# Two-layer transformer trunk with Strassen FFNs, gated scan/convolution and sink-attention mixers

A Trainium2 kernel in Tile, and a series of changes to it. Each change is traced through the code, then its result is given.

The kernel keeps 640 tokens of width 1024 in the SBUF tile `xt` and passes them through two layers, each an FFN, a mixer and a second FFN, with modulated norms between. TensorE multiplies float32r high and low parts into PSUM banks. The FFN splits its tokens into two halves of 320 and runs seven Strassen jobs per hidden block after the first two, in four parts that each end in `project_out`. ScalarE and VectorE split operands, evacuate PSUM and apply norms, while modulation vectors are computed by `mod_piece` or by fillers placed between jobs. A Python allocator hands out 18 slots and 16 pairs by name, and Tile orders all accesses from the access history of the tiles behind those names.

## The inputs

The reference program's inputs, by name, type and shape:

~~~text
x_prompt: float32 [1, 128, 1024]
x_sample: float32 [1, 512, 1024]
c: float32 [1, 1024]
state_hgrn: float32 [1, 1, 2, 4, 128, 128]
cache_k: float32 [1, 1, 128, 4, 64]
cache_v: float32 [1, 1, 128, 4, 64]
c_ctx: float32 [1024]
w_mod: float32 [2, 1024, 9216]
b_mod: float32 [2, 9216]
norm_g: float32 [2, 3, 1024]
ffn_w_in: float32 [2, 2, 1024, 5632]
ffn_w_out: float32 [2, 2, 2816, 1024]
ev_w_in: float32 [1, 1024, 3584]
ev_w_out: float32 [1, 1024, 1024]
conv_w: float32 [1, 31, 512]
conv_b: float32 [1, 512]
conv_ln_g: float32 [1, 512]
conv_ln_b: float32 [1, 512]
hg_lb_raw: float32 [2, 3, 512]
hg_norm_g: float32 [1, 128]
od_w_in: float32 [1, 1024, 1536]
od_w_out: float32 [1, 1024, 1024]
q_norm_g: float32 [1, 64]
k_norm_g: float32 [1, 64]
sinks: float32 [1, 16]
~~~

## The kernel

This version passes the check below. Parts that the changes do not touch are left out, as marked.

~~~python
import collections
from contextlib import ExitStack
import concourse.bass as bass
import concourse.tile as tile
from concourse import mybir
from concourse._compat import with_exitstack
F32 = mybir.dt.float32
F32R = mybir.dt.float32r
I32 = mybir.dt.int32
U8 = mybir.dt.uint8
AF = mybir.ActivationFunctionType
ALU = mybir.AluOpType
AX = mybir.AxisListType
P = 128
D = 1024
KD = D // P
TP, TS = 128, 512
T = TP + TS
CH = 384
CHUNKS = ((CH, T - CH), (0, CH))
DFF = 2816
HALVES = ((320, 320), (0, 320))
HW = 320
PARTS = ((0, 6), (6, 6), (12, 6), (18, 4))
HEADS = 4
LEVELS = 7
NB = T // P
CONV_W = 31
N_PAIRS, N_SLOTS, N_WIDE = 16, 18, 6
WIDE, WIDE_ROOM = T + 45, 704
AHEAD = 400
FIRST = 100000
PE_TICKS = 0.32
TAILS = {6: (3, 2), 4: (4, 3), 2: (7, 6)}
PLAIN, EARLY, FIRST_TWO = 2, 2, 2
IN_SHARE = 0.4
POST_AHEAD = 200
KEPT = 10
APART = {6: 2, 4: 3, 2: 4}
SKIP = 2
ODD_START = (1, 1, 0, 0)
LAG, GROUPS = 1, (1, 2, 1)
STEP, NORM_STEP = 2800, 3500
SPLIT_AHEAD = 100
EPS = 1e-6
EVEN_ORDER = "b0 a0 a1 q0 s0 c1 g0 q1 d0 s1 c2 g1 c3 n0 q2 d1 s2 v1 g2 q3 d2 s3 g3 x0 e0 m06 d3 m68".split()
NEG = -1.0e30
R_COND, R_BMOD, R_NG, R_CB, R_CG, R_CLB, R_LB, R_HG, R_QK, R_CW = 0, 16, 160, 208, 212, 216, 220, 244, 245, 247
N_ROWS = 371
def segments(c0, n):
    out = []
    if c0 < TP:
        out.append((c0, min(TP, c0 + n) - c0, 0))
    s = max(c0, TP)
    if c0 + n > s:
        out.append((s, c0 + n - s, 1))
    return out
def cut(n):
    return CHUNKS if n % 3 == 1 else HALVES
def blocks(c0, w):
    return [min(t, c0 + w - P) for t in range(c0, c0 + w, P)]
def run(steps):
    for _ in steps:
        pass
class Trunk:
    def __init__(self, ctx, tc, i, o):
        self.tc, self.nc, self.i, self.o = tc, tc.nc, i, o
        pool = lambda name, bufs: ctx.enter_context(tc.tile_pool(name=name, bufs=bufs))
# ... lines 69 to 73 left out
        self.stp.tile([P, 48], F32, name="pad", bufs=1)
# ... lines 75 to 80 left out
        self.psum = ctx.enter_context(tc.tile_pool(name="psum", bufs=1, space=bass.MemoryType.PSUM))
# ... lines 82 to 87 left out
    def pair(self, name, dtype=F32):
        assert name not in self.held, name
        j = self.free_pairs.pop(0)
        self.held[name] = ("pair", j)
        return self.slots.tile([P, 2, T], dtype, tag=f"pair{j}", name=name)
# ... lines 93 to 98 left out
    def slot(self, name, dtype=F32, n=T):
        assert name not in self.held, name
        if n > T:
            j = next(j for j in self.free_slots if j < N_WIDE)
            self.free_slots.remove(j)
            self.held[name] = ("slot", j)
            return self.slots.tile([P, WIDE_ROOM], dtype, tag=f"slot{j}", name=name)[:, :n]
        never = float("inf")
        halves = [x for x in self.halves if x[2] == dtype]
        age = {"half": self.freed["half", halves[0][0], halves[0][1]] if halves else never,
               "slot": self.freed["slot", self.free_slots[0]] if self.free_slots else never,
               "pair": self.freed["pair", self.free_pairs[0]] if self.free_pairs else never}
        order = ("slot", "half", "pair")
        if self.spread_out:
            order = sorted(order, key=age.get) if dtype == F32 else ("slot", "half", "pair")
            if dtype == F32 and len(self.free_slots) <= KEPT:
                order = sorted(("half", "pair"), key=age.get) + ["slot"]
        kind = next(k for k in order if age[k] < never)
        if kind == "slot":
            j = next((j for j in self.free_slots if j >= N_WIDE and not self.spread_out), self.free_slots[0])
            self.free_slots.remove(j)
            self.held[name] = ("slot", j)
            return self.slots.tile([P, WIDE_ROOM if j < N_WIDE else T], dtype, tag=f"slot{j}", name=name)[:, :n]
        if kind == "half":
            half = halves[0]
            self.halves.remove(half)
        else:
            j = self.free_pairs.pop(0)
            t = self.slots.tile([P, 2, T], dtype, tag=f"pair{j}", name=name)
            half = (j, 0, dtype, t)
            self.halves.append((j, 1, dtype, t))
            self.freed["half", j, 1] = self.freed["pair", j]
        self.held[name] = ("half", half)
        return half[3][:, half[1], :n]
    def free(self, *names):
        for name in names:
            kind, j = self.held.pop(name)
            if kind == "two":
                self.free(f"{name}hi", f"{name}lo")
                continue
            if kind == "all":
                self.free(*j)
                continue
            self.clock += 1
            if kind == "half":
                self.halves.append(j)
                self.freed["half", j[0], j[1]] = self.clock
                kind, j = "pair", j[0]
                both = [x for x in self.halves if x[0] == j]
                if len(both) < 2:
                    continue
                self.halves = [x for x in self.halves if x[0] != j]
            self.freed[kind, j] = self.clock
            (self.free_slots if kind == "slot" else self.free_pairs).append(j)
# ... lines 153 to 158 left out
    def ps(self, kind, name):
        ring = self.bank[kind]
        ring.append(ring.pop(0))
        return self.psum.tile([P, 512], F32, tag=f"bank{ring[-1]}", name=name)
    def mm(self, name):
        return self.ps("mm", name)
    def aux(self, name):
        return self.ps("aux", name)
    def fill(self, n=1):
        for _ in range(n):
            if self.fillers:
                self.fillers.pop(0)()
    def plan(self, n, shares):
        total, at, done = sum(shares), 0.0, 0
        self.points = []
        for share in shares:
            at += share
            upto = min(n, int(n * at / total + 0.999))
            self.points.append(upto - done)
            done = upto
    def point(self):
        if self.points:
            self.fill(self.points.pop(0))
    def constants(self):
        nc, c, i = self.nc, self.const, self.i
        self.ident = c.tile([P, P], F32, name="ident")
        nc.sync.dma_start(out=self.ident, in_=i["ident"])
        self.one = c.tile([P, 1], F32, name="one")
        nc.gpsimd.memset(self.one, 1.0)
        self.zero = c.tile([P, 1], F32, name="zero")
        nc.gpsimd.memset(self.zero, 0.0)
        self.eps = c.tile([P, 1], F32, name="eps")
        nc.gpsimd.memset(self.eps, EPS)
        self.eps5 = c.tile([P, 1], F32, name="eps5")
        nc.gpsimd.memset(self.eps5, 1e-5)
        self.ones_d = c.tile([P, 1], F32, name="ones_d")
        nc.gpsimd.memset(self.ones_d, 1.0 / D)
        self.ones_v = c.tile([P, 1], F32, name="ones_v")
        nc.gpsimd.memset(self.ones_v, 1.0 / P)
        self.ones_c = c.tile([P, P], F32, name="ones_c")
        nc.gpsimd.memset(self.ones_c, 1.0 / 512)
        self.bones = c.tile([P, 2], F32, name="bones")
        nc.gpsimd.memset(self.bones, 0.0)
        nc.gpsimd.memset(self.bones[0:64, 0:1], 1.0 / 64)
        nc.gpsimd.memset(self.bones[64:128, 1:2], 1.0 / 64)
        self.vecs = c.tile([P, 3 * P], F32, name="vecs")
        self.cond = c.tile([P, KD, 2], F32, name="cond")
        self.pick = c.tile([P, 33], F32, name="pick")
        self.modv = [c.tile([P, 9, KD, 2], F32, name=f"modv{l}") for l in range(2)]
        self.modA = c.tile([P, 6, KD, 2], F32, name="modA")
        self.modG = c.tile([P, 6, KD, 2], F32, name="modG")
    def vec_block(self, b):
        nc = self.nc
        n = min(P, N_ROWS - b * P)
        vr = self.slot(f"vr{b}", n=P)
        nc.sync.dma_start(out=vr[0:n, :], in_=self.i["vecs"][b * P:b * P + n, :])
        ps = self.aux(f"vps{b}")
        nc.tensor.transpose(ps[:, 0:n], vr[0:n, :], self.ident[0:n, 0:n])
        nc.scalar.copy(out=self.vecs[:, b * P:b * P + n], in_=ps[:, 0:n])
        self.free(f"vr{b}")
    def load_x(self):
        nc, i = self.nc, self.i
        self.xt = self.xp.tile([P, KD, T], F32, name="x")
        self.X = [self.xt[:, k, :] for k in range(KD)]
        rows = []
        for b in range(NB):
            src = i["x_prompt"][0] if b == 0 else i["x_sample"][0, (b - 1) * P:b * P, :]
            halves = []
            for h in range(2):
                r = self.slot(f"xr{b}_{h}", n=512)
                (nc.scalar, nc.sync)[h].dma_start(out=r, in_=src[:, h * 512:(h + 1) * 512])
                halves.append(r)
            rows.append(halves)
        return rows
    def transpose_x(self, rows):
        nc = self.nc
        sums = self.small.tile([P, 16], F32, tag="rs", name="xsum", bufs=4)
        for b in range(NB):
            for h in range(2):
                sq = self.tmp.tile([P, 512], F32, tag="tmp", name="xsq")
                nc.scalar.activation(out=sq, in_=rows[b][h], func=AF.Square,
                                     accum_out=sums[:, h * NB + b:h * NB + b + 1])
                ps = self.mm(f"xps{b}_{h}")
                for j in range(4):
                    nc.tensor.transpose(ps[:, j * P:(j + 1) * P], rows[b][h][:, j * P:(j + 1) * P], self.ident)
                nc.vector.tensor_copy(self.xt[:, h * 4:h * 4 + 4, b * P:(b + 1) * P],
                                      ps.rearrange("p (j t) -> p j t", t=P))
                self.free(f"xr{b}_{h}")
        r = self.small.tile([P, 16], F32, tag="rs", name="r_x", bufs=4)
        r = r[:, 0:NB]
        nc.vector.tensor_tensor(out=r, in0=sums[:, 0:NB], in1=sums[:, NB:2 * NB], op=ALU.add)
        nc.scalar.activation(out=r, in_=r, func=AF.Sqrt, scale=1.0 / D, bias=self.eps)
        nc.vector.reciprocal(out=r, in_=r)
        pb = []
        for c, (c0, w) in enumerate(HALVES):
            pb.append(self.ps("acc", f"nb0_{c}"))
            for b in range(NB):
                t0, t1 = max(b * P, c0), min(b * P + P, c0 + w)
                if t0 < t1:
                    self.spread(r[:, b:b + 1], pb[c][:, t0 - c0:t1 - c0], t0 - b * P)
        return pb
    def conditions(self):
        nc = self.nc
        self.cond32 = self.slot("cond32", n=KD * 32).rearrange("p (k c) -> p k c", c=32)
        nc.gpsimd.memset(self.cond32, 0.0)
        nc.gpsimd.memset(self.pick, 0.0)
        nc.gpsimd.memset(self.pick[:, 1:2], 1.0)
        for c in range(2):
            for out in (self.cond32, self.cond):
                nc.scalar.activation(out=out[:, :, c], in_=self.vecs[:, R_COND + c * KD:R_COND + (c + 1) * KD],
                                     func=AF.Silu)
    def mod_piece(self, l, slot, q):
        nc = self.nc
        ps = self.aux(f"mps{l}_{slot}_{q}")
        for kh in range(2):
            raw = self.load_w(self.i["w_mod"][l, kh * 512:(kh + 1) * 512, slot * D + q * 256:slot * D + (q + 1) * 256],
                              f"wm{l}_{slot}_{q}_{kh}")
            for j in range(4):
                nc.tensor.matmul(ps[32 * j:32 * j + 32, 0:256], lhsT=self.cond32[:, kh * 4 + j, :], rhs=raw[:, j, :],
                                 start=(kh == 0), stop=(kh == 1), tile_position=(0, 32 * j), skip_group_check=True)
        sb = self.tmp.tile([P, 512], F32, tag="tmp", name=f"msb{l}_{slot}_{q}")[:, 0:256]
        nc.scalar.copy(out=sb, in_=ps[:, 0:256])
        for t in range(2):
            nc.tensor.transpose(ps[:, 256 + t * P:256 + (t + 1) * P], sb[:, t * P:(t + 1) * P], self.ident)
        ks = slice(2 * q, 2 * q + 2)
        nc.vector.tensor_reduce(out=self.modv[l][:, slot, ks, :],
                                in_=ps[:, 256:512].rearrange("p (t j c) -> p t c j", j=4, c=32)[:, :, 0:2, :],
                                axis=AX.X, op=ALU.add)
        self.mod_use(l, slot, ks)
    def mod_step(self, l, slot, k):
        nc = self.nc
        if k == 0:
            self.mod_acc[l, slot] = [[self.slot(f"ma{slot}_{c}_{j}", n=512) for j in range(2)] for c in range(2)]
        w = self.load_w(self.i["w_mod"][l, k * P:(k + 1) * P, slot * D:(slot + 1) * D], f"wm{l}_{slot}_{k}")
        for c in range(2):
            for j in range(2):
                acc, part = self.mod_acc[l, slot][c][j], w[:, 0, j * 512:(j + 1) * 512]
                col = self.cond[:, k, c:c + 1]
                if k == 0:
                    nc.vector.tensor_scalar(out=acc, in0=part, scalar1=col, scalar2=None, op0=ALU.mult)
                else:
                    nc.vector.scalar_tensor_tensor(out=acc, in0=part, scalar=col, in1=acc, op0=ALU.mult, op1=ALU.add)
    def mod_sum(self, l, slot):
        nc = self.nc
        ps = self.ps("mod", f"mps{l}_{slot}")
        acc = self.mod_acc.pop((l, slot))
        for c in range(2):
            for j in range(4):
                nc.tensor.matmul(ps[32 * j:32 * j + 32, 0:256], lhsT=self.pick[:, 1 - c:33 - c],
                                 rhs=acc[c][j // 2][:, (j % 2) * 256:(j % 2 + 1) * 256],
                                 start=(c == 0), stop=(c == 1), tile_position=(0, 32 * j), skip_group_check=True)
        self.free(*[f"ma{slot}_{c}_{j}" for c in range(2) for j in range(2)])
        sb = self.tmp.tile([P, 512], F32, tag="tmp", name=f"msb{l}_{slot}")[:, 0:256]
        nc.scalar.copy(out=sb, in_=ps[:, 0:256])
        for t in range(2):
            nc.tensor.transpose(ps[:, 256 + t * P:256 + (t + 1) * P], sb[:, t * P:(t + 1) * P], self.ident)
        src = ps[:, 256:512].rearrange("p (t j c) -> p j t c", j=4, c=32)[:, :, :, 0:2]
        nc.vector.tensor_copy(self.modv[l][:, slot].rearrange("p (j t) c -> p j t c", t=2), src)
        self.mod_use(l, slot, slice(0, KD))
    def mod_use(self, l, slot, ks):
        nc = self.nc
        m = self.modv[l][:, slot, ks, :]
        nk = ks.stop - ks.start
        wide = lambda r: (self.vecs[:, r + ks.start:r + ks.stop].rearrange("p (k o) -> p k o", o=1)
                          .to_broadcast([P, nk, 2]))
        nc.vector.tensor_tensor(out=m, in0=m, in1=wide(R_BMOD + l * 72 + slot * KD), op=ALU.add)
        i, kind = divmod(slot, 3)
        n = l * 3 + i
        if kind == 1:
            nc.vector.scalar_tensor_tensor(out=self.modA[:, n, ks], in0=m, scalar=1.0, in1=wide(R_NG + n * KD),
                                           op0=ALU.add, op1=ALU.mult)
        if kind == 2:
            nc.vector.tensor_scalar(out=self.modG[:, n, ks], in0=m, scalar1=(1.0 if i == 1 else 0.5), scalar2=None,
                                    op0=ALU.mult)
    def mod_slot(self, l, slot):
        return [(lambda k=k: self.mod_step(l, slot, k)) for k in range(KD)] + [lambda: self.mod_sum(l, slot)]
    def square_into(self, k, c0, n, c):
        nc = self.nc
        if k == 0:
            if c == 0:
                self.acc, self.accs = self.slot("acc"), []
            nc.scalar.activation(out=self.acc[:, c0:c0 + n], in_=self.X[0][:, c0:c0 + n], func=AF.Square)
            return
        if k >= KD - self.apart:
            if c == 0:
                self.accs.append(self.slot(f"apart{k}"))
            a = self.accs[k - KD + self.apart]
            nc.scalar.activation(out=a[:, c0:c0 + n], in_=self.X[k][:, c0:c0 + n], func=AF.Square)
            return
        sq = self.tmp.tile([P, 512], F32, tag="tmp", name="sq")
        nc.scalar.activation(out=sq[:, 0:n], in_=self.X[k][:, c0:c0 + n], func=AF.Square)
        nc.gpsimd.tensor_tensor(out=self.acc[:, c0:c0 + n], in0=self.acc[:, c0:c0 + n], in1=sq[:, 0:n], op=ALU.add)
    def rstd(self, sq_tiles, blocks, scale_col, eps, name, eng=None):
        nc = self.nc
        ps = self.aux(f"rs_{name}")
        m = len(blocks)
        for j, t0 in enumerate(blocks):
            for a, (s, s0) in enumerate(sq_tiles):
                nc.tensor.matmul(ps[:, j:j + 1], lhsT=s[:, t0 - s0:t0 - s0 + P], rhs=scale_col,
                                 start=(a == 0), stop=(a == len(sq_tiles) - 1), skip_group_check=True)
        r = self.small.tile([P, 16], F32, tag="rs", name=f"r_{name}", bufs=4)
        if eng:
            nc.scalar.activation(out=r[:, 0:m], in_=ps[:, 0:m], func=AF.Identity, bias=eps)
            self.inv_root(r[:, 0:m], r[:, 0:m], 1.0, name, eng)
        else:
            nc.scalar.activation(out=r[:, 0:m], in_=ps[:, 0:m], func=AF.Sqrt, bias=eps)
            nc.vector.reciprocal(out=r[:, 0:m], in_=r[:, 0:m])
        return r
    def inv_root(self, r, x, scale, name, eng=None):
        nc = self.nc
        eng = eng or nc.gpsimd
        a = self.small.tile([P, 3, 12], F32, tag="root", name=f"root_{name}", bufs=1)[:, :, 0:x.shape[1]]
# ... lines 371 to 386 left out
        tt(t, t, x)
        eng.tensor_scalar(out=u, in0=t, scalar1=0.375 * scale, scalar2=-1.25 * scale, op0=ALU.mult, op1=ALU.add)
        tt(u, u, t)
        add_times(r, u, 1.875 * scale, y)
    def spread(self, col, out, first=0):
        n = out.shape[1]
        if n == P:
            self.nc.tensor.transpose(out, col.to_broadcast([P, P]), self.ident)
        else:
            self.nc.tensor.matmul(out, lhsT=col.to_broadcast([P, P]), rhs=self.ident[:, first:first + n], start=True,
                                  stop=True, skip_group_check=True)
    def norm_stats(self, n, c):
        c0, w = cut(n)[c]
        starts = blocks(c0, w)
        r = self.rstd([(a, 0) for a in (self.acc, *self.accs)], starts, self.ones_d, self.eps, f"n{n}_{c}")
        pb = self.mm(f"nb{n}_{c}")
        done = c0
        for j, t0 in enumerate(starts):
            self.spread(r[:, j:j + 1], pb[:, done - c0:t0 + P - c0], done - t0)
            done = t0 + P
        if c == 1:
            self.free("acc", *[f"apart{k}" for k in range(KD - self.apart, KD)])
        return pb
    def norm_apply(self, n, c, pb, ks):
        nc = self.nc
        c0, w = CHUNKS[c]
        shift = self.modv[n // 3][:, 3 * (n % 3)]
        for k in ks:
            if c == 0:
                self.hhi[k], self.hlo[k] = self.two(f"h{k}", F32R)
            t = self.tmp.tile([P, 512], F32, tag="tmp", name="nt")
            for s0, sn, g in segments(c0, w):
                a = slice(s0 - c0, s0 - c0 + sn)
                b = slice(s0, s0 + sn)
                nc.vector.scalar_tensor_tensor(out=t[:, a], in0=self.X[k][:, b], scalar=self.modA[:, n, k, g:g + 1],
                                               in1=pb[:, a], op0=ALU.mult, op1=ALU.mult)
                nc.scalar.activation(out=self.hhi[k][:, b], in_=t[:, a], func=AF.Identity,
                                     bias=shift[:, k, g:g + 1])
                nc.vector.scalar_tensor_tensor(out=self.hlo[k][:, b], in0=t[:, a], scalar=shift[:, k, g:g + 1],
                                               in1=self.hhi[k][:, b].bitcast(F32), op0=ALU.add, op1=ALU.subtract)
    def norm_chunk(self, n, c):
        self.norm_part(n, c, self.norm_stats(n, c), range(KD))
    def norm_part(self, n, c, pb, ks):
        if n % 3 == 1:
            self.norm_apply(n, c, pb, ks)
        else:
            for q in range(ks.start // 2, ks.stop // 2):
                self.norm_pair(n, c, pb, q)
    def norm_pair(self, n, c, pb, q, ks=(0, 4)):
        nc = self.nc
        t0, w = HALVES[c]
        shift = self.modv[n // 3][:, 3 * (n % 3)]
        if c == 0 and 0 in ks:
            self.full[q] = self.pair(f"hf{q}").rearrange("p d t -> p (d t)")
        f = self.full[q].rearrange("p (c t) -> p c t", t=HW)
        for half in ks:
            k, col = q + half, (((0, 3), (1, 2))[c])[half // 4]
            for s0, sn, g in segments(t0, w):
                a = slice(s0 - t0, s0 - t0 + sn)
                nc.vector.scalar_tensor_tensor(out=f[:, col, a], in0=self.X[k][:, s0:s0 + sn],
                                               scalar=self.modA[:, n, k, g:g + 1], in1=pb[:, a],
                                               op0=ALU.mult, op1=ALU.mult)
                nc.scalar.activation(out=f[:, col, a], in_=f[:, col, a], func=AF.Identity, bias=shift[:, k, g:g + 1])
        if c == 0 and len(ks) == 2:
            self.B["11", q], self.B["21", q] = self.parts("bc", q, f[:, 0:4:3])
            return
        for half in ks:
            nm, col = ((("11", 0), ("21", 3)), (("12", 1), ("22", 2)))[c][half // 4]
            b = self.slot(f"b{nm}_{q}", F32R)
            self.B[nm, q] = b[:, 0:HW], b[:, HW:]
            self.split_x(f[:, col], *self.B[nm, q])
            if nm != "12":
                self.operand.append(f"b{nm}_{q}")
    def parts(self, name, q, src):
        hi, lo = (self.slot(f"{name}{p}{q}", F32R) for p in ("hi", "lo"))
        view = lambda a: a.rearrange("p (c t) -> p c t", t=HW)
        self.split_x(src, view(hi), view(lo))
        self.operand += [f"{name}hi{q}", f"{name}lo{q}"]
        return [(hi[:, c * HW:(c + 1) * HW], lo[:, c * HW:(c + 1) * HW]) for c in range(2)]
    def norm_sums(self, q):
        nc = self.nc
        flat = self.full[q]
        f = flat.rearrange("p (c t) -> p c t", t=HW)
        t = self.slot(f"t13_{q}"), self.slot(f"t24_{q}")
        nc.vector.tensor_tensor(out=t[0], in0=flat[:, HW:3 * HW], in1=flat[:, 0:2 * HW], op=ALU.subtract)
        nc.gpsimd.tensor_tensor(out=t[1][:, 0:HW], in0=t[0][:, HW:], in1=f[:, 0], op=ALU.add)
        nc.gpsimd.tensor_tensor(out=t[1][:, HW:], in0=f[:, 3], in1=t[1][:, 0:HW], op=ALU.subtract)
        view = lambda a: a.rearrange("p (c t) -> p c t", t=HW)
        self.B["T1", q], self.B["T3", q] = self.parts("tc", q, view(t[0]))
        self.B["T2", q], self.B["T4", q] = self.parts("td", q, view(t[1]))
        self.free(f"hf{q}", f"t13_{q}", f"t24_{q}")
    def free_operand(self):
        self.free(*self.operand)
        self.operand = []
    def free_h(self):
        self.free(*[f"h{k}" for k in range(KD)])
    def load_w(self, ap, name):
        nk, w = ap.shape[0] // P, ap.shape[1]
        with self.tc.high_priority(offset=AHEAD):
            raw = self.rawp.tile([P, KD * P], F32, tag="raw", name=f"raw_{name}")[:, 0:nk * w]
            raw = raw.rearrange("p (k m) -> p k m", m=w)
            self.nc.sync.dma_start(out=raw, in_=ap.rearrange("(k p) m -> p k m", p=P))
        return raw
    def split_w(self, raw, name):
        nc = self.nc
        nk, w = raw.shape[1:]
        with self.tc.high_priority(offset=SPLIT_AHEAD):
            hi, lo = (self.wp.tile([P, KD * P], F32R, tag="w", name=f"w{t}_{name}")[:, 0:nk * w]
                      .rearrange("p (k m) -> p k m", m=w) for t in ("hi", "lo"))
            self.split_x(raw, hi, lo)
        return [hi[:, k] for k in range(nk)], [lo[:, k] for k in range(nk)]
    def split_w_slots(self, raw, name):
        nk = raw.shape[1]
        view = lambda a: a.rearrange("p (k m) -> p k m", m=P)
        parts, names = ([], []), []
        with self.tc.high_priority(offset=AHEAD):
            def slot():
                names.append(f"{name}_{len(names)}")
                return view(self.slot(names[-1], F32R))
            a = min(nk, 5)
            if a > 2:
                runs = [(0, a, slot(), slot())]
            else:
                a, runs = 0, []
            rest = nk - a
            if rest > 2:
                runs.append((a, rest, slot(), slot()))
            elif rest:
                t = slot()
                runs.append((a, rest, t, t[:, rest:]))
            for k0, n, hi, lo in runs:
                self.split_x(raw[:, k0:k0 + n], hi[:, 0:n], lo[:, 0:n])
                for part, t in zip(parts, (hi, lo)):
                    part += [t[:, k] for k in range(n)]
        self.held[name] = ("all", names)
        return parts
    def split_x(self, src, hi, lo):
        nc = self.nc
        nc.scalar.copy(out=hi, in_=src)
        nc.vector.tensor_tensor(out=lo, in0=src, in1=hi.bitcast(F32), op=ALU.subtract)
    def product(self, *args):
        run(self.product_steps(*args))
    def product_steps(self, ps, w, x, c0, n):
# ... lines 530 to 532 left out
        for k in range(nk):
# ... lines 534 to 537 left out
            yield
    def ffn_first(self, l, which, j):
        w = self.i["ffn_w_in"][l, which]
        return [(w[:, o + j * P:o + (j + 1) * P], f"w{nm}{l}{which}_{j}") for nm, o in (("g", 0), ("u", DFF))]
    def prefetch(self):
        for ap, name in self.upcoming:
            self.ready[name] = self.split_w_slots(self.load_w(ap, name), name)
        self.upcoming = []
    def weights(self, ap, name):
        return self.ready.get(name) or self.split_w(self.load_w(ap, name), name)
    def done(self, name):
        if self.ready.pop(name, None):
            self.free(name)
    def ffn(self, l, which, n, last):
        w_out = self.i["ffn_w_out"][l, which]
        pairs = {}
        mm = self.bank["mm"]
        ring = {"b": mm[0:3], "c": mm[3:5], "a": mm[5:6]}
        g = {}
        def bank(kind, name):
            ring[kind].append(ring[kind].pop(0))
            return self.psum.tile([P, 512], F32, tag=f"bank{ring[kind][-1]}", name=name)[:, 0:HW]
        def do(j, i):
            p = pairs.setdefault(j, dict(done=set()))
            for r, nm in enumerate(("gate", "up")):
                if nm not in p and (r == 0 or i not in (1, 2)):
                    p[nm] = self.load_w(*self.ffn_first(l, which, j)[r])
            self.strassen(p, j, i, bank, g)
        plain = EARLY if n == 0 else PLAIN
        order = [(j, c) for j in range(plain) for c in range(2)]
        if n:
# ... lines 569 to 578 left out
        for part, (f0, fn) in enumerate(PARTS):
            js = list(range(f0, f0 + fn))
            if part == 0:
                js = js[plain:]
                first = js[:FIRST_TWO]
                jobs += [(j, i) for j in first for i in (1, 2)]
                jobs += [(first[0], i) for i in (5, 6, 3, 7)]
                for j, nxt in zip(first, first[1:]):
                    jobs += [(nxt, 5), (j, 4), (nxt, 6), (nxt, 3), (nxt, 7)]
                nxt = js[FIRST_TWO]
                jobs += [(nxt, 1), (first[-1], 4)] + [(nxt, i) for i in (5, 6, 2, 7, 3, 4)]
                js = js[FIRST_TWO + 1:]
            jobs += [(j, i) for j in js for i in (1, 5, 6, 2, 7, 3, 4)]
            ends[len(jobs)] = part
        self.points = self.points[plain:]
        for at, (j, i) in enumerate(jobs):
            do(j, i)
            if i == 4:
                self.point()
                if (l, which, j) in self.pieces:
                    self.mod_piece(*self.pieces.pop((l, which, j)))
                    if not self.pieces:
                        self.free("cond32")
            if at + 1 in ends:
                part = ends[at + 1]
                f0, fn = PARTS[part]
                if part == len(PARTS) - 1:
                    self.free_operand()
                js = range(f0, f0 + fn)
                run(self.project_out(w_out[f0 * P:(f0 + fn) * P, :], [g[j][0] for j in js], [g[j][1] for j in js], n,
                                     final=(part == len(PARTS) - 1), last=last))
                self.free(*[f"g{j}" for j in js])
        if not last:
            self.norm_chunk(n + 1, 1)
    def plain_pair(self, j, c, w, g):
# ... lines 614 to 624 left out
        s = self.stp.tile([P, HW], F32, tag="st", name="sil")
# ... lines 626 to 628 left out
    def strassen(self, p, j, i, bank, g):
# ... lines 630 to 638 left out
        with self.tc.high_priority(offset=SPLIT_AHEAD):
# ... lines 640 to 649 left out
            w = self.wp.tile([P, KD * P], F32R, tag="w", name=f"ws{i}_{j}").rearrange("p (k m) -> p k m", m=P)
# ... lines 651 to 667 left out
        with self.tc.high_priority(offset=POST_AHEAD):
            if i in (1, 5, 6):
                p[i] = t = self.stp.tile([P, HW], F32, tag="st", name=f"st{i}")
# ... lines 671 to 683 left out
    def hidden(self, g, j, c, s):
# ... lines 685 to 688 left out
        self.split_x(s, hi[:, t0:t0 + HW], lo[:, t0:t0 + HW])
    def project_out(self, w, xhi, xlo, n, final, last=False):
        nc = self.nc
        def weights(m, slotted=False):
            raw = self.load_w(w[:, m * P:(m + 1) * P], f"o{n}_{m}")
            return (self.split_w_slots if slotted else self.split_w)(raw, f"o{n}_{m}")
# ... lines 695 to 737 left out
    def root_table(self, after):
        r = self.small.tile([P, 16], F32, tag="rs", name="root", bufs=4)
        self.nc.scalar.activation(out=r[:, 0:1], in_=after, func=AF.Sqrt, scale=0.0, bias=self.eps)
    def store_y(self, m):
# ... lines 742 to 754 left out
        nc.scalar.dma_start(out=o["y_sample"][0].rearrange("(b p) d -> p b d", p=P)[:, :, m * P:(m + 1) * P],
                            in_=y[:, P:T].rearrange("p (b d) -> p b d", d=P))
    def project(self, w_ap, name, fine=False):
        w = self.weights(w_ap, name)
        for t0, n in CHUNKS:
# ... lines 760 to 767 left out
    def project_tokens(self, w_ap, dst, name):
# ... lines 769 to 771 left out
        for b in (3, 4, 0, 1, 2):
            ps = self.mm(f"pt_{name}{b}")
            for k in range(KD):
                hi, lo = (a[k % 4] for a in ws[k // 4])
                xh, xl = (a[k][:, b * P:(b + 1) * P] for a in (self.hhi, self.hlo))
                for j, (x, w) in enumerate(((xh, hi), (xh, lo), (xl, hi))):
                    self.last_mm = nc.tensor.matmul(ps[:, 0:256], lhsT=x, rhs=w, start=(k == 0 and j == 0),
                                                    stop=(k == KD - 1 and j == 2))
            for out, c0, n in dst(b):
                nc.scalar.copy(out=out, in_=ps[:, c0:c0 + n])
            self.pe_time += 256 * 3 * KD * PE_TICKS
            self.dve_time += 2 * 1130 / NB
            self.tick()
            yield
    def even_constants(self):
        nc, c, i = self.nc, self.const, self.i
        self.masks = c.tile([P, LEVELS, P], U8, name="masks")
        for l0, nl in ((0, 4), (4, 3)):
            m32 = self.slot(f"mask{l0}", n=nl * P).rearrange("p (l t) -> p l t", t=P)
            nc.sync.dma_start(out=m32, in_=i["masks"][:, l0:l0 + nl])
            nc.vector.tensor_copy(self.masks[:, l0:l0 + nl], m32)
            self.free(f"mask{l0}")
        raw = self.vecs[:, R_LB:R_LB + 24].rearrange("p (d j h) -> p d j h", d=2, j=3)
        lb = c.tile([P, 2, HEADS], F32, name="lb")
        m = self.small.tile([P, 2, HEADS], F32, tag="lbm", name="lbm")
        e = self.small.tile([P, 2, 3, HEADS], F32, tag="lbe", name="lbe")
        nc.vector.tensor_tensor(out=m, in0=raw[:, :, 0], in1=raw[:, :, 1], op=ALU.max)
        nc.vector.tensor_tensor(out=m, in0=m, in1=raw[:, :, 2], op=ALU.max)
        for j in range(3):
            nc.vector.tensor_tensor(out=e[:, :, j], in0=raw[:, :, j], in1=m, op=ALU.subtract)
        nc.scalar.activation(out=e, in_=e, func=AF.Exp)
        nc.vector.tensor_tensor(out=m, in0=e[:, :, 0], in1=e[:, :, 1], op=ALU.add)
        nc.vector.tensor_tensor(out=m, in0=m, in1=e[:, :, 2], op=ALU.add)
        nc.vector.reciprocal(out=m, in_=m)
        nc.vector.tensor_tensor(out=lb, in0=e[:, :, 0], in1=m, op=ALU.mult)
        self.lb_mid, self.lb_half = (c.tile([P, 2, HEADS], F32, name=f"lb_{n}") for n in ("mid", "half"))
        nc.vector.tensor_scalar(out=self.lb_half, in0=lb, scalar1=-0.5, scalar2=0.5, op0=ALU.mult, op1=ALU.add)
        nc.vector.tensor_tensor(out=self.lb_mid, in0=lb, in1=self.lb_half, op=ALU.add)
        taps = self.vecs[:, R_CW:N_ROWS]
        nc.vector.tensor_scalar(out=taps, in0=taps, scalar1=0.5, scalar2=None, op0=ALU.mult)
    def conv_tile(self, ct, w, by_chunk=False):
        nc = self.nc
        sg, x = self.slot(f"csg{ct}"), self.slot(f"pad{ct}", n=WIDE)
# ... lines 815 to 819 left out
        def gate(ps, t0, n):
            nc.scalar.activation(out=sg[:, t0:t0 + n], in_=ps, func=AF.Tanh, scale=0.5)
            self.tick()
# ... lines 823 to 849 left out
    def front(self, ins, n):
        self.marker = ins
        self.dve_time += n + 60
    def background(self, last=False):
        if not self.taps:
            return
# ... lines 856 to 859 left out
    def tick(self):
        if self.scans and self.pe_time - self.stepped >= STEP:
            self.stepped = self.pe_time
            self.step(self.scans)
        if self.norm and not self.taps and self.pe_time - self.norm_stepped >= NORM_STEP:
            self.norm_stepped = self.pe_time
            self.step(self.norm)
        self.background()
    def step(self, jobs):
        with self.tc.issue_after(self.last_mm.ins):
            if next(jobs[0][1], self) is self:
                jobs.pop(0)
    def drain(self, jobs, last):
        while any(x[0] <= last for x in jobs):
            self.step(jobs)
# ... lines 875 to 936 left out
    def hgrn_scan(self, h, qf, gates):
# ... lines 938 to 946 left out
        A = self.slot(f"A{h}")
# ... lines 948 to 960 left out
        for lv in range(LEVELS):
            w = 1 << lv
            n = T // (2 * w)
            def mixed(a, b0, nb):
                at = a[:, 0, 2 * w * b0:]
                return bass.AP(at.tensor, at.offset, [at.ap[0], [2 * w, nb], [T + w, 2], [1, w]])
# ... lines 967 to 1063 left out
    def even_mixer(self, n):
# ... lines 1065 to 1072 left out
        names = [f"cy{c}" for c in range(4)] + [f"og{h}" for h in range(HEADS)]
        def values(c2):
            self.v += [self.slot(f"v{h}") for h in (2 * c2, 2 * c2 + 1)]
            c0 = 1024 + 3 * 512 + c2 * 256
# ... lines 1077 to 1120 left out
    def odd_constants(self):
        nc, c, i = self.nc, self.const, self.i
        self.sink = c.tile([P, 16], F32, name="sink")
        nc.sync.dma_start(out=self.sink, in_=i["sinks"].to_broadcast([P, 16]))
        self.nsink = c.tile([P, 16], F32, name="nsink")
        nc.vector.tensor_scalar(out=self.nsink, in0=self.sink, scalar1=-1.0, scalar2=None, op0=ALU.mult)
# ... lines 1127 to 1149 left out
    def odd_keys(self, w, i, fine=False):
# ... lines 1151 to 1154 left out
        r = self.small.tile([P, 16], F32, tag="rs", name=f"hr_k{i}", bufs=4)
# ... lines 1156 to 1200 left out
    def head_squares(self, ps, t0, n, r, name):
        nc = self.nc
        sq = self.tmp.tile([P, 512], F32, tag="tmp", name=f"sq_{name}")
# ... lines 1204 to 1210 left out
    def odd_queries(self, w, i):
        nc = self.nc
        qg = self.slot(f"qg{i}")
        r = self.small.tile([P, 16], F32, tag="rs", name=f"hr_q{i}", bufs=4)
# ... lines 1215 to 1232 left out
    UNITS = ((-1, 128, 256, (0,)), (0, 384, 384, (1, 2, 5)), (0, 512, 128, (1, 2, 5, 3)),
             (128, 512, 128, (2, 5, 3, 4)), (256, 384, 0, (5, 3, 4)))
    def attend_scores(self, i, b):
# ... lines 1236 to 1238 left out
        if b == 0:
            self.st[i] = self.small.tile([P, 3, 2 * NB], F32, tag="st8", name=f"st8_{i}")
# ... lines 1241 to 1312 left out
    def odd_mixer(self, n):
# ... lines 1314 to 1350 left out
        self.banks(6, 0, 1)
        self.spread_out = False
        self.free("av0", "av1", "av2", "band")
        run(self.mix_out(self.i["od_w_out"][0], n, KD // 2, KD, names))
    def run(self):
        with self.tc.high_priority(offset=FIRST):
            self.constants()
            self.vec_block(0)
            self.conditions()
            self.vec_block(1)
            rows = self.load_x()
        self.bank = {"mm": [1, 2, 3, 4], "acc": [5, 6], "aux": [0, 7]}
        pb = self.transpose_x(rows)
        for q in (0, 2, 1, 3):
            for s in (1, 0):
                self.mod_piece(0, s, q)
            if q == 0:
                for t in range(EARLY):
                    self.upcoming += self.ffn_first(0, 0, t)
                self.prefetch()
            for k in (2 * q, 2 * q + 1):
                for c in range(2):
                    self.norm_pair(0, c, pb[c], k % 4, (k // 4 * 4,))
        self.banks(6, 0, 1)
        slots = lambda l, which: [f for s in which for f in self.mod_slot(l, s)]
        pieces = [((0, 0), (0, 2)), ((0, 1), (0, 8)), ((1, 0), (1, 2))]
        self.pieces = {(*at, j + 2): (*what, j) for at, what in pieces for j in range(4)}
        shares = [x for part, (f0, fn) in enumerate(PARTS) for x in
                  [IN_SHARE if f0 + j > 3 else 0.0 for j in range(fn)] + [1.0] * (KD if part < len(PARTS) - 1 else KD - TAILS[fn][0])]
        for l, which, mods in ((0, 0, [(0, (4, 3, 5, 7, 6))]), (0, 1, [(1, (1, 0, 4, 3))]),
                               (1, 0, [(1, (5, 7, 6, 8))]), (1, 1, [])):
            for ml, ms in mods:
                self.fillers += slots(ml, ms)
            if (l, which) == (0, 0):
                self.fillers.append(lambda: (self.vec_block(2), self.even_constants(), self.odd_constants()))
            self.plan(len(self.fillers), shares)
            if (l, which) == (0, 0):
                w = self.i["ev_w_in"][0]
                self.upcoming = [(w[:, c:c + P], nm) for c, nm in ((512, "cg0"), (0, "ca0"))]
            if (l, which) == (1, 0):
                self.upcoming = [(self.i["od_w_in"][0][:, 1024:1024 + P], "ok0")]
            if (l, which) == (0, 1):
                self.upcoming = self.ffn_first(1, 0, 0)
            if (l, which) == (1, 1):
                self.banks(6)
            self.ffn(l, which, 3 * l + 2 * which, (l, which) == (1, 1))
            if which == 0:
                self.upcoming = self.ffn_first(l, 1, 0)
                (self.even_mixer, self.odd_mixer)[l](3 * l + 1)
@with_exitstack
def trunk_kernel(ctx: ExitStack, tc: tile.TileContext, ins, outs):
    Trunk(ctx, tc, ins, outs).run()
_PASS = ["x_prompt", "x_sample", "state_hgrn", "cache_k", "cache_v", "w_mod", "ffn_w_in", "ffn_w_out", "ev_w_in",
         "ev_w_out", "od_w_in", "od_w_out", "sinks"]
_OUTS = {"y_prompt": (1, 128, 1024), "y_sample": (1, 512, 1024), "new_state": (1, 1, 2, 4, 128, 128),
# ... lines 1406 to 1424 left out
def _arrays(inputs):
# ... lines 1426 to 1430 left out
    rows += [np.tile(np.asarray(inputs[n]).reshape(1, 64), (1, 2)) for n in ("q_norm_g", "k_norm_g")]
# ... lines 1432 to 1435 left out
def kernel(**inputs):
# ... lines 1437 to 1440 left out
    ins = {n: nc.dram_tensor(f"in_{n}", a.shape, mybir.dt.from_np(a.dtype), kind="ExternalInput").ap()
           for n, a in arrays.items()}
    outs = {n: nc.dram_tensor(f"out_{n}", s, F32, kind="ExternalOutput").ap() for n, s in _OUTS.items()}
# ... lines 1444 to 1448 left out
~~~

## The check

Each version is built for the chip and then run in the instruction-level simulator with its race detector on. The run must end, and the outputs must be finite and agree with the reference within bounds. A version can fail by a data race (a PSUM bank conflict among them), a semaphore race, a deadlock, NaN or inf, wrong values, a read of memory that it has not written, or a refusal by the build. The simulator fills memory that was never written with NaN and refuses most reads of bytes that still belong to an earlier tile. Tile gives a tile its slot at its first write; tiles of one tag take their slots in the order in which the code first writes them, while other ready work may be reordered; a deadlock over slots is found when the kernel is built.

## Change 1, to the kernel above

This one passes the check and is taken as given; a later change starts from it.

~~~diff
--- before.py
+++ after.py
@@ -43,7 +43,7 @@
 STEP, NORM_STEP = 2800, 3500
 SPLIT_AHEAD = 100
 EPS = 1e-6
-EVEN_ORDER = "b0 a0 a1 q0 s0 c1 g0 q1 d0 s1 c2 g1 c3 n0 q2 d1 s2 v1 g2 q3 d2 s3 g3 x0 e0 m06 d3 m68".split()
+EVEN_ORDER = "b0 a0 a1 q0 s0 c1 g0 q1 d0 s1 c2 g1 c3 n0 q2 d1 s2 v1 g2 q3 g3 d2 s3 x0 e0 m06 d3 m68".split()
 NEG = -1.0e30
 R_COND, R_BMOD, R_NG, R_CB, R_CG, R_CLB, R_LB, R_HG, R_QK, R_CW = 0, 16, 160, 208, 212, 216, 220, 244, 245, 247
 N_ROWS = 371
@@ -278,6 +278,9 @@
                                  start=(kh == 0), stop=(kh == 1), tile_position=(0, 32 * j), skip_group_check=True)
         sb = self.tmp.tile([P, 512], F32, tag="tmp", name=f"msb{l}_{slot}_{q}")[:, 0:256]
         nc.scalar.copy(out=sb, in_=ps[:, 0:256])
+        return lambda: self.mod_turn(l, slot, q, ps, sb)
+    def mod_turn(self, l, slot, q, ps, sb):
+        nc = self.nc
         for t in range(2):
             nc.tensor.transpose(ps[:, 256 + t * P:256 + (t + 1) * P], sb[:, t * P:(t + 1) * P], self.ident)
         ks = slice(2 * q, 2 * q + 2)
@@ -308,12 +311,17 @@
                                  rhs=acc[c][j // 2][:, (j % 2) * 256:(j % 2 + 1) * 256],
                                  start=(c == 0), stop=(c == 1), tile_position=(0, 32 * j), skip_group_check=True)
         self.free(*[f"ma{slot}_{c}_{j}" for c in range(2) for j in range(2)])
-        sb = self.tmp.tile([P, 512], F32, tag="tmp", name=f"msb{l}_{slot}")[:, 0:256]
+        sb = self.slot(f"msb{l}_{slot}", n=256)
         nc.scalar.copy(out=sb, in_=ps[:, 0:256])
+        self.mod_acc[l, slot] = ps, sb
+    def mod_last(self, l, slot):
+        nc = self.nc
+        ps, sb = self.mod_acc.pop((l, slot))
         for t in range(2):
             nc.tensor.transpose(ps[:, 256 + t * P:256 + (t + 1) * P], sb[:, t * P:(t + 1) * P], self.ident)
         src = ps[:, 256:512].rearrange("p (t j c) -> p j t c", j=4, c=32)[:, :, :, 0:2]
         nc.vector.tensor_copy(self.modv[l][:, slot].rearrange("p (j t) c -> p j t c", t=2), src)
+        self.free(f"msb{l}_{slot}")
         self.mod_use(l, slot, slice(0, KD))
     def mod_use(self, l, slot, ks):
         nc = self.nc
@@ -331,7 +339,8 @@
             nc.vector.tensor_scalar(out=self.modG[:, n, ks], in0=m, scalar1=(1.0 if i == 1 else 0.5), scalar2=None,
                                     op0=ALU.mult)
     def mod_slot(self, l, slot):
-        return [(lambda k=k: self.mod_step(l, slot, k)) for k in range(KD)] + [lambda: self.mod_sum(l, slot)]
+        return ([(lambda k=k: self.mod_step(l, slot, k)) for k in range(KD)]
+                + [lambda: self.mod_sum(l, slot), lambda: self.mod_last(l, slot)])
     def square_into(self, k, c0, n, c):
         nc = self.nc
         if k == 0:
@@ -591,14 +600,18 @@
             jobs += [(j, i) for j in js for i in (1, 5, 6, 2, 7, 3, 4)]
             ends[len(jobs)] = part
         self.points = self.points[plain:]
+        turn = None
         for at, (j, i) in enumerate(jobs):
             do(j, i)
+            if i == 6 and (l, which, j) in self.pieces:
+                turn = self.mod_piece(*self.pieces.pop((l, which, j)))
+                if not self.pieces:
+                    self.free("cond32")
             if i == 4:
                 self.point()
-                if (l, which, j) in self.pieces:
-                    self.mod_piece(*self.pieces.pop((l, which, j)))
-                    if not self.pieces:
-                        self.free("cond32")
+                if turn:
+                    turn()
+                turn = None
             if at + 1 in ends:
                 part = ends[at + 1]
                 f0, fn = PARTS[part]
@@ -1363,7 +1376,7 @@
         pb = self.transpose_x(rows)
         for q in (0, 2, 1, 3):
             for s in (1, 0):
-                self.mod_piece(0, s, q)
+                self.mod_piece(0, s, q)()
             if q == 0:
                 for t in range(EARLY):
                     self.upcoming += self.ffn_first(0, 0, t)
~~~

## Change 2, to the kernel above

~~~diff
--- before.py
+++ after.py
@@ -469,8 +469,8 @@
         f = flat.rearrange("p (c t) -> p c t", t=HW)
         t = self.slot(f"t13_{q}"), self.slot(f"t24_{q}")
         nc.vector.tensor_tensor(out=t[0], in0=flat[:, HW:3 * HW], in1=flat[:, 0:2 * HW], op=ALU.subtract)
-        nc.gpsimd.tensor_tensor(out=t[1][:, 0:HW], in0=t[0][:, HW:], in1=f[:, 0], op=ALU.add)
-        nc.gpsimd.tensor_tensor(out=t[1][:, HW:], in0=f[:, 3], in1=t[1][:, 0:HW], op=ALU.subtract)
+        nc.vector.tensor_tensor(out=t[1][:, 0:HW], in0=t[0][:, HW:], in1=f[:, 0], op=ALU.add)
+        nc.vector.tensor_tensor(out=t[1][:, HW:], in0=f[:, 3], in1=t[1][:, 0:HW], op=ALU.subtract)
         view = lambda a: a.rearrange("p (c t) -> p c t", t=HW)
         self.B["T1", q], self.B["T3", q] = self.parts("tc", q, view(t[0]))
         self.B["T2", q], self.B["T4", q] = self.parts("td", q, view(t[1]))
@@ -783,6 +783,10 @@
             self.dve_time += 2 * 1130 / NB
             self.tick()
             yield
+    def late_constants(self):
+        self.vec_block(2)
+        self.even_constants()
+        self.odd_constants()
     def even_constants(self):
         nc, c, i = self.nc, self.const, self.i
         self.masks = c.tile([P, LEVELS, P], U8, name="masks")
@@ -799,7 +803,9 @@
         nc.vector.tensor_tensor(out=m, in0=m, in1=raw[:, :, 2], op=ALU.max)
         for j in range(3):
             nc.vector.tensor_tensor(out=e[:, :, j], in0=raw[:, :, j], in1=m, op=ALU.subtract)
-        nc.scalar.activation(out=e, in_=e, func=AF.Exp)
+        zero = self.small.tile([P, 1], F32, tag="lbz", name="lbz", bufs=1)
+        nc.vector.tensor_scalar(out=zero, in0=self.X[0][:, 0:1], scalar1=0.0, scalar2=0.0, op0=ALU.min, op1=ALU.max)
+        nc.scalar.activation(out=e, in_=e, func=AF.Exp, bias=zero)
         nc.vector.tensor_tensor(out=m, in0=e[:, :, 0], in1=e[:, :, 1], op=ALU.add)
         nc.vector.tensor_tensor(out=m, in0=m, in1=e[:, :, 2], op=ALU.add)
         nc.vector.reciprocal(out=m, in_=m)
~~~

The change moves an addition and a subtraction of `norm_sums` from GpSimd to the vector engine, adds a method `late_constants`, and gives the `Exp` of `even_constants` a bias tile computed from `self.X[0]`. Two things are to be checked: whether the `lbz` tile is zero in every partition and ordered after a write of `X[0]`, and whether each half of `t[1]` is computed from finished values.

`lbz` is a `[P, 1]` tile, and one `tensor_scalar` writes all 128 partitions with max(min(x, 0), 0). The first step gives at most 0 and the second lifts it to 0, for every finite x. Its source, `self.X[0][:, 0:1]`, is filled in `transpose_x` by the copy into `self.xt[:, h * 4:h * 4 + 4, b * P:(b + 1) * P]` at `b` = 0, `h` = 0, traced before any `ffn`. Tile's access history makes the read wait for the last write traced before it, and makes `Exp` wait for `zero`. The result is exp(e + 0).

The first subtraction leaves f2 − f1 in `t[0][:, HW:]`. The second instruction adds `f[:, 0]` into columns 0 to 319 of `t[1]`; the third subtracts that from `f[:, 3]` into columns 320 to 639. All three now run on one engine. "VectorE: DVE Perf Modes" in the Trainium skill says that program order does not make such a read after a write safe. Tile records both edges and emits the semaphores, so each half reads finished values. Every input starts at partition 0, in one quadrant.

Verdict: it passes the check.

Result: the version passed the check.

## Change 3, on top of change 2

~~~diff
--- before.py
+++ after.py
@@ -267,12 +267,12 @@
             for out in (self.cond32, self.cond):
                 nc.scalar.activation(out=out[:, :, c], in_=self.vecs[:, R_COND + c * KD:R_COND + (c + 1) * KD],
                                      func=AF.Silu)
-    def mod_piece(self, l, slot, q):
+    def mod_piece(self, l, slot, q, homes=None):
         nc = self.nc
         ps = self.aux(f"mps{l}_{slot}_{q}")
         for kh in range(2):
-            raw = self.load_w(self.i["w_mod"][l, kh * 512:(kh + 1) * 512, slot * D + q * 256:slot * D + (q + 1) * 256],
-                              f"wm{l}_{slot}_{q}_{kh}")
+            ap = self.i["w_mod"][l, kh * 512:(kh + 1) * 512, slot * D + q * 256:slot * D + (q + 1) * 256]
+            raw = homes[slot, q, kh] if homes else self.load_w(ap, f"wm{l}_{slot}_{q}_{kh}")
             for j in range(4):
                 nc.tensor.matmul(ps[32 * j:32 * j + 32, 0:256], lhsT=self.cond32[:, kh * 4 + j, :], rhs=raw[:, j, :],
                                  start=(kh == 0), stop=(kh == 1), tile_position=(0, 32 * j), skip_group_check=True)
@@ -487,6 +487,12 @@
             raw = raw.rearrange("p (k m) -> p k m", m=w)
             self.nc.sync.dma_start(out=raw, in_=ap.rearrange("(k p) m -> p k m", p=P))
         return raw
+    def raw_pair(self, ap, name, ring=False):
+        nk, w = ap.shape[0] // P, ap.shape[1]
+        raw = (self.rawp.tile([P, KD * P], F32, tag="raw", name=f"raw_{name}") if ring
+               else self.pair(name).rearrange("p d t -> p (d t)"))[:, 0:nk * w].rearrange("p (k m) -> p k m", m=w)
+        self.nc.sync.dma_start(out=raw, in_=ap.rearrange("(k p) m -> p k m", p=P))
+        return raw
     def split_w(self, raw, name):
         nc = self.nc
         nk, w = raw.shape[1:]
@@ -552,7 +558,7 @@
         w_out = self.i["ffn_w_out"][l, which]
         pairs = {}
         mm = self.bank["mm"]
-        ring = {"b": mm[0:3], "c": mm[3:5], "a": mm[5:6]}
+        ring = {"b": mm[0:3], "c": mm[3:5], "a": mm[5:6] + self.bank["aux"][0:1]}
         g = {}
         def bank(kind, name):
             ring[kind].append(ring[kind].pop(0))
@@ -1367,13 +1373,24 @@
             rows = self.load_x()
         self.bank = {"mm": [1, 2, 3, 4], "acc": [5, 6], "aux": [0, 7]}
         pb = self.transpose_x(rows)
+        homes, first = {}, []
+        with self.tc.high_priority(offset=FIRST):
+            for q in (0, 2, 1, 3):
+                for s in (1, 0):
+                    for kh in range(2):
+                        ap = self.i["w_mod"][0, kh * 512:(kh + 1) * 512, s * D + q * 256:s * D + (q + 1) * 256]
+                        homes[s, q, kh] = self.raw_pair(ap, f"wm{s}_{q}_{kh}", q < 2)
+                if q == 0:
+                    first += [(self.raw_pair(ap, f"raw_{nm}"), nm) for ap, nm in self.ffn_first(0, 0, 0)]
         for q in (0, 2, 1, 3):
             for s in (1, 0):
-                self.mod_piece(0, s, q)
+                self.mod_piece(0, s, q, homes)
+                if q > 1:
+                    self.free(*[f"wm{s}_{q}_{kh}" for kh in range(2)])
             if q == 0:
-                for t in range(EARLY):
-                    self.upcoming += self.ffn_first(0, 0, t)
-                self.prefetch()
+                for raw, nm in first:
+                    self.ready[nm] = self.split_w_slots(raw, nm)
+                    self.free(f"raw_{nm}")
             for k in (2 * q, 2 * q + 1):
                 for c in range(2):
                     self.norm_pair(0, c, pb[c], k % 4, (k // 4 * 4,))
@@ -1388,7 +1405,7 @@
             for ml, ms in mods:
                 self.fillers += slots(ml, ms)
             if (l, which) == (0, 0):
-                self.fillers.append(lambda: (self.vec_block(2), self.even_constants(), self.odd_constants()))
+                self.fillers.append(self.late_constants)
             self.plan(len(self.fillers), shares)
             if (l, which) == (0, 0):
                 w = self.i["ev_w_in"][0]
~~~

The change loads the first modulation and FFN weights early through `raw_pair`, into `raw` buffers and pairs, and adds an `aux` bank to ring `"a"` in `ffn`. Two things are to be checked: whether every `raw_pair` load gets its buffer while earlier `homes` await `mod_piece`, and whether the bank shared by `"a"` and `aux` is always released by one tile before the next needs it.

`raw_pair` runs 16 times for `homes` and twice for `first`. The eight calls with `q < 2` write tag `raw` in the order in which `mod_piece` reads them: `q` 0 then 1, `s` 1 then 0, `kh` 0 then 1. A `raw` load without a buffer therefore waits for matmuls whose loads, `cond32` and `aux` bank come earlier; no later load feeds them. The other ten take pairs, 10 of 16; the two of `first` are freed before `hf0` and `hf1` are taken, and the four of `q` = 2 before `hf2` and `hf3`. `cond32` and eight weight slots leave nine slots for the 16 `b` tiles, so seven of these take halves of four more pairs, and no more than 10 pairs are held at once. Each load is 1,024 columns, inside a pair's 1,280, and `free` returns each pair after its reader.

`bank` and `ps` name the same tag for the shared bank, so a first write there waits for every accessor of the tile before it. `mod_piece`, `vec_block` and `rstd` write and last read their `aux` tile inside one call, so a later `"a"` tile waits only for issued instructions. An `"a"` tile holds an FFN product of weights and operands. The `aux` results, among them `modG`, `vecs` and a later norm's `r`, feed no product traced earlier. No circle closes.

Verdict: it passes the check.

Result: the version passed the check.

## Change 4, on top of change 1

~~~diff
--- before.py
+++ after.py
@@ -603,14 +603,14 @@
         turn = None
         for at, (j, i) in enumerate(jobs):
             do(j, i)
-            if i == 6 and (l, which, j) in self.pieces:
-                turn = self.mod_piece(*self.pieces.pop((l, which, j)))
-                if not self.pieces:
-                    self.free("cond32")
             if i == 4:
                 self.point()
-                if turn:
-                    turn()
+                if (l, which, j) in self.pieces:
+                    turn = self.mod_piece(*self.pieces.pop((l, which, j)))
+                    if not self.pieces:
+                        self.free("cond32")
+            elif turn and i == 6:
+                turn()
                 turn = None
             if at + 1 in ends:
                 part = ends[at + 1]
~~~

The change starts each `mod_piece` in `ffn` after job 4 of its `j` and runs the returned `turn` at the next job 6. Two things are to be checked: whether `ps` and `sb` can be held over all work issued before that job 6, and whether every `mod_turn` writes its columns of `modv` and `modG` before `project_out` or a norm reads them.

Part 0 skips `plain` = 2 blocks, so its jobs 4 and 6, from the first 4 on, run (2, 4), (3, 6), (3, 4), (4, 6), (4, 4), (5, 6), (5, 4). Each 6 closes the piece that the 4 before it opened, so one `ps` and one `sb` are open at a time. Tile releases neither before its later accessors, so their values survive the delay.

`mod_turn` reaches `mod_use`, which for slot 2 of layer 0 writes `self.modG[:, n, ks]` with `n` = 0 and `ks` = `slice(2 * q, 2 * q + 2)`. The turns at (3, 6), (4, 6) and (5, 6) fill columns 0 to 5. `constants` creates `modG` without a memset.

The job (5, 4) opens the piece for `q` = 3 and also ends part 0, so `project_out` for `n` = 0 is traced in that same iteration. The pending `turn` needs the next job 6, (6, 6) in part 1. `project_out`, in lines left out here, gates its output blocks with `modG`, and columns 6 and 7 have no earlier write for Tile to wait on. They are read unwritten; a chip would scale by leftover bytes.

Verdict: it reads memory that it has not written, or goes out of bounds.

Result: the version read memory that it had not written, or went out of bounds.

~~~text
RuntimeError: Attempt to read data for sbuf tensor modG_109 (id: 21) accessed memory that's uninitialized
~~~
